# A change to a kernel

A Trainium2 kernel in raw Bass. Each change is traced through the code before it is run; then its result is given, and at the end why.

## The inputs

From the reference program:

~~~python
D_MODEL = 1024
BATCH = 1
SEQ = 512
DEPTH = 1
F32 = jnp.float32
CHUNK = 64
N_BRANCH = 4
BRANCH_WIDTH = D_MODEL
EPS = 1e-6
SSM_HEAD_DIM = 64
SSM_HEADS = BRANCH_WIDTH // SSM_HEAD_DIM
SSM_GROUPS = 4
SSM_STATE = 128
SSM_CONV = 4
SSM_XBC = BRANCH_WIDTH + 2 * SSM_GROUPS * SSM_STATE
LRU_BLOCKS = 16
LRU_BLOCK = BRANCH_WIDTH // LRU_BLOCKS
LRU_CONV = 4
LRU_C = 8.0
RET_HEADS = 8
RET_QK_DIM = 64
RET_V_DIM = BRANCH_WIDTH // RET_HEADS
RET_QK = RET_HEADS * RET_QK_DIM
ROPE_BASE = 10000.0
RWKV_HEAD = 64
RWKV_HEADS = BRANCH_WIDTH // RWKV_HEAD
RWKV_W_LORA = 64
RWKV_A_LORA = 64
RWKV_G_LORA = 128
RWKV_IN = 3 * BRANCH_WIDTH + RWKV_W_LORA + RWKV_A_LORA + RWKV_G_LORA
RWKV_LN_EPS = 64e-5
D_FF = 256 * ((8 * D_MODEL // 3 + 255) // 256)
FFN_CONV = 3
IN_SPLITS = (BRANCH_WIDTH, SSM_XBC, SSM_HEADS,
             BRANCH_WIDTH, BRANCH_WIDTH,
             RET_QK, RET_QK, BRANCH_WIDTH, BRANCH_WIDTH,
             RWKV_IN,
             N_BRANCH * D_MODEL)
def setup_inputs(seed=0):
    out = dict(first_inputs(seed))
    for name, value in second_inputs(seed + 1).items():
        if name != "x":
            out[name + "_2"] = value
    return out
def setup_inputs(seed=0):
    import zlib
    import numpy as np
    out = dict(_drawn_inputs(seed))
    spreads = {}
    factors = {'c_2': 8.0,
     'ctx_2': 8.0,
     'c_ctx_2': 8.0,
     'w_mod_2': 8.0,
     'b_mod_2': 8.0,
     'norm_mix_2': 8.0,
     'norm_ffn_2': 8.0,
     'w_in_2': 8.0,
     'conv_qkv_2': 8.0,
     'a_log_2': 8.0,
     'dt_bias_2': 8.0,
     'gdn_norm_2': 8.0,
     'na_rpb_2': 8.0,
     'w_out_2': 8.0,
     'w_router_2': 8.0,
     'w_gate_2': 8.0,
     'w_up_2': 8.0,
     'w_down_2': 8.0}
    for name, (base, spread) in spreads.items():
        noise = np.random.default_rng([zlib.crc32(name.encode()), seed]).standard_normal(out[name].shape)
        drawn = base * np.exp(spread * noise) if base else spread * noise
        out[name] = __import__('jax').numpy.asarray(drawn.astype(out[name].dtype))
    for name, factor in factors.items():
        out[name] = (out[name] * factor).astype(out[name].dtype)
    return out
~~~

## The kernel

This version passes the check below. Parts that the changes do not touch are left out, as marked.

~~~python
from contextlib import ExitStack
import numpy as np
import concourse.bass as bass
from concourse import mybir
F32 = mybir.dt.float32
ALU = mybir.AluOpType
ACT = mybir.ActivationFunctionType
AX = mybir.AxisListType
P = 128
D = 1024
KT = D // P
T = 512
TT = T // P
# ... lines 14 to 20 left out
H_PL = 0
MRG_PL = 8
RING_PL = 16
RING = 6
WORK = RING_PL + 2 * RING
PAIRS = 8
# ... lines 27 to 36 left out
_n = 0
for _name, _k in COLS:
# ... lines 39 to 45 stand in the diff
          ("fold", 16),
          ("flip", 128), ("every16", 128),
          ("strictC", 64), ("inclC", 64), ("levelC", 6 * 64), ("identC", 64), ("swap", 128),
          ("strictTC", 64), ("inclTC", 64), ("levelTC", 6 * 64)]
CONST_AT = {}
_n = 0
for _name, _k in CONSTS:
    CONST_AT[_name] = _n
    _n += _k
NCONST = _n
def consts():
    c = np.zeros((P, NCONST), np.float32)
    def put(name, a):
        c[:a.shape[0], CONST_AT[name]:CONST_AT[name] + a.shape[1]] = a
    i = np.arange(P)
    put("ident", np.eye(P))
    put("ones", np.ones((P, P)))
# ... lines 63 to 68 stand in the diff
    rot = np.zeros((P, P), np.float32)
    for b in (0, 64):
# ... lines 71 to 73 left out
    put("rot", rot)
# ... lines 75 to 96 left out
    both = lambda m: np.concatenate([m[:64, :64], m[:64, :64]], axis=0).astype(np.float32)
# ... lines 98 to 105 left out
    put("every16", np.tile((i % 16 != 0).astype(np.float32), (P, 1)))
    return c
def ret_tables():
    lg = np.log1p(-np.exp2(-5.0 - np.arange(8)))
# ... lines 110 to 121 left out
        self.sem, self.n = sem, 0
# ... lines 123 to 126 left out
class Core:
    def __init__(self, nc, ctx, dram):
        self.nc, self.ctx, self.dram = nc, ctx, dram
        self.phases = None
        self.arena = self.sb("arena", PLANES * T)
        self.params = self.sb("params", NCOLS)
# ... lines 133 to 138 stand in the diff
        self.pieces = 0
        self.ahead = 0
        self.plan, self.planned = [], 0
# ... lines 142 to 146 left out
        self.st_mul, self.st_cop, self.st_sumd, self.st_sump, self.st_asm, self.st_t = (
            self.sem(f"halves_{x}") for x in ("product", "copied", "sum_dve", "sum_pool", "assembled", "turned"))
# ... lines 149 to 156 left out
    def sb(self, name, n):
        return self.ctx.enter_context(self.nc.sbuf_tensor(name, [P, n], F32))
    def sem(self, name):
        s = (self.phases or self.ctx).enter_context(self.nc.semaphore(name))
        if self.phases:
            self.used.append(s)
        return s
# ... lines 164 to 171 left out
    def pl(self, i, n=1):
        return self.arena[:, i * T:(i + n) * T]
# ... lines 174 to 176 left out
    def const(self, name, n=None):
        a = CONST_AT[name]
        return self.cst[:, a:a + (n or dict(CONSTS)[name])]
    def bank(self, b):
        return self.ps[:, b, :]
# ... lines 182 to 185 left out
        def _(sp):
            for dst, src in moves:
                sp.dma_start(dst, src).then_inc(done, 16)
            sp.wait_ge(done, 16 * len(moves))
def plan(k, step, *args, ring=False, **more):
    k.plan.append((step, args, more, ring))
def run_plan(k):
    for n, (step, args, more, _) in enumerate(k.plan):
        if step is project_phase or step is down_phase or step is experts_phase or "fills" in more:
            following = []
            for later, a, extra, ring in k.plan[n + 1:]:
                if ring:
                    break
                if later is project_phase:
                    following = [p[0] for j in a[1] for p in j["pieces"]][:RING]
                    break
                if later is down_phase:
                    following = down_pieces(a[1])[:RING]
                    break
                if "fills" in extra:
                    following = [f[0] for f in extra["fills"]][:RING]
                    break
                if later is experts_phase:
                    following = [expert_source(k, *piece) for piece in expert_order()[:RING]]
# ... lines 210 to 228 left out
        for i, (src, _, _) in enumerate(self.fills):
# ... lines 230 to 238 left out
        for _ in range(min(count, KT * len(self.fills) - self.step)):
# ... lines 240 to 259 left out
def project_phase(k, jobs, following=(), beside=None, moves=(), ahead=None, side=None, halves=None, afterwards=None, tail=None):
# ... lines 261 to 420 left out
                        nc.vector.tensor_tensor(dst, src, j["gate"], ALU.mult).then_inc(k.dve_evac, 1)
                    else:
                        nc.vector.tensor_tensor(j["gate"], src, j["gate"], ALU.mult).then_inc(k.dve_evac, 1)
                        dve.wait_ge(k.dve_evac, evac[i][1])
                        link(nc.vector.tensor_tensor(dst, dst, j["gate"], ALU.add))
# ... lines 426 to 428 left out
                    nc.vector.scalar_tensor_tensor(out=dst, in0=src, scalar=j["scale"], in1=j["add"], op0=ALU.mult,
                                                   op1=ALU.add).then_inc(k.dve_evac, 1)
# ... lines 431 to 447 left out
def down_phase(k, jobs, planes, turned, sums, copies, following=(), beside=None, tail=None):
# ... lines 449 to 491 left out
        bank, h = (6, u % 2) if n == "P4" else (3 * (u % 2) + i // 2, i % 2)
# ... lines 493 to 499 left out
        def _(sp):
            for i, src in enumerate(pieces):
                g = piece0 + i
                if i < k.ahead:
                    continue
                if g >= RING:
                    sp.wait_ge(k.piece_done, g - RING + 1)
                sp.dma_start(slot(g)[:, :src.shape[-1]], src).then_inc(k.loaded[g % RING], 16)
            load_following(k, sp, following)
# ... lines 509 to 547 left out
        def _(act):
            for u in range(PAIRS_):
                act.wait_ge(*product(NP * u + NP - 1, "P2"))
                if u >= 1:
                    act.wait_ge(*evac(2 * u - 1))
                nc.scalar.activation(c1, half(u, "P1"), ACT.Copy).then_inc(copied, 1)
                if tail is not None:
                    for c in (2 * u, 2 * u + 1):
                        act.wait_ge(*evac(c))
                        tail.square(act, c)
# ... lines 558 to 641 left out
def fast_phase(k, jobs, h, following=(), beside=None, moves=(), ahead=None, afterwards=None, tail=None, side=None):
# ... lines 643 to 693 left out
    turned = lambda u, n: (k.st_t, t0 + 4 * u["set"] + 1 + ("T1", "T3", "T2", "T4").index(n))
# ... lines 695 to 711 left out
        before = splits[u["s"] - 1] if u["s"] else None
# ... lines 713 to 736 left out
    with nc.Block() as block:
# ... lines 738 to 760 left out
        def _(pool):
            if beside is not None:
                beside(pool)
            if h.pool:
                for n in ("S1", "S3"):
                    sum_op(pool, nc.gpsimd, splits[0], n, k.st_sump)
                for u in splits[1:]:
                    sum_op(pool, nc.gpsimd, u, "S1", k.st_sump)
                    sum_op(pool, nc.gpsimd, u, "S3", k.st_sump)
            if afterwards is not None:
                afterwards(pool)
# ... lines 772 to 864 left out
        def _(act):
# ... lines 866 to 900 left out
            late = None
# ... lines 902 to 987 left out
                        nc.vector.tensor_tensor(dst, src, j["gate"], ALU.mult).then_inc(k.dve_evac, 1)
                    else:
                        nc.vector.tensor_tensor(j["gate"], src, j["gate"], ALU.mult).then_inc(k.dve_evac, 1)
                        dve.wait_ge(*j["evac"])
                        link(nc.vector.tensor_tensor(dst, dst, j["gate"], ALU.add))
                elif j.get("scale") is not None:
                    nc.vector.scalar_tensor_tensor(out=dst, in0=src, scalar=j["scale"], in1=j["add"], op0=ALU.mult,
                                                   op1=ALU.add).then_inc(k.dve_evac, 1)
# ... lines 996 to 1063 left out
    def __init__(self, k, src, dst, weight, scratch, bank=7, n=T, shift=None, early=False, squares=KT):
# ... lines 1065 to 1095 left out
        ins = self.k.nc.tensor.matmul(self.sums, self.k.const("ones"), self.sq(c), start=(c == 0), stop=(c == KT - 1), skip_group_check=True)
# ... lines 1097 to 1116 left out
        self.k, self.planes, self.gates, self.weight = k, planes, gates, weight
        self.sq = lambda c: k.pl(scratch + c)
        self.rows = k.pl(scratch + 4)[0:4, :]
    def begin(self):
        self.squared, self.summed, self.inverse, self.root, self.spread, self.used, self.ready = (
            self.k.sem(f"ln_{x}") for x in ("squared", "summed", "inverse", "root", "spread", "used", "ready"))
# ... lines 1123 to 1147 left out
            k.nc.tensor.matmul(k.bank(6 + c % 2), k.const("sel")[0:4, c * P:(c + 1) * P], self.rows, start=True, stop=True).then_inc(self.spread, 1)
# ... lines 1149 to 1198 left out
        self.k, self.last, self.first, self.acc, self.turned, self.weights, self.ffn_weight = k, last, first, acc, turned, weights, ffn_weight
# ... lines 1200 to 1219 left out
            ins = k.nc.tensor.transpose(k.bank(6)[:, t * P:(t + 1) * P], self.turned[:, t * P:(t + 1) * P], k.const("ident"))
# ... lines 1221 to 1240 left out
        g, row = n % 4, n // 4
        ins = k.nc.tensor.matmul(out[32 * g:32 * g + 32, :], wide[:, 3 - row:35 - row], k.pl(acc + n), start=(row == 0), stop=(row == 3),
                                 skip_group_check=True)
# ... lines 1244 to 1281 left out
    ones = k.pl(w + 30)[0:48, :]
# ... lines 1283 to 1295 left out
    y_ok, y_out = k.sem("m_y_ok"), k.sem("m_y_out")
# ... lines 1297 to 1299 left out
        def _(sp):
            fill.sync(sp, following)
# ... lines 1302 to 1342 left out
                ins = nc.tensor.transpose(k.bank(6)[0:48, i * P:(i + 1) * P], dta[:, i, :], k.const("ident"))
# ... lines 1344 to 1346 left out
                ins = nc.tensor.transpose(k.bank(5)[:, 16 * i:16 * i + 16], rel[0:16, OFF[i]:OFF[i] + P], k.const("ident")[0:16, 0:16])
# ... lines 1348 to 1353 left out
                    ins = nc.tensor.transpose(k.bank(n % 2)[:, c * P:(c + 1) * P], k.pl(xs + 4 * part + c)[:, i * P:(i + 1) * P], k.const("ident"))
# ... lines 1355 to 1381 left out
                                ins = nc.tensor.matmul(out, k.const("sel")[rows, h * P:(h + 1) * P], rel[rows, lo:hi], start=True, stop=True)
# ... lines 1383 to 1399 left out
        def _(pool):
            for c in range(8):
                pool.wait_ge(y_out, c + 1)
                k.pool_chain(pool, nc.gpsimd.tensor_tensor(k.pl(y0 + c), k.pl(y0 + c), k.pl(z + c), ALU.mult))
# ... lines 1404 to 1442 left out
                        link(nc.vector.tensor_tensor(diag(cb(c // 2)), diag(cb(c // 2)), k.const("causal").unsqueeze(1).broadcast_to([P, TT, P]), ALU.mult))
# ... lines 1444 to 1448 left out
def lru_phase(k, gate, xc, r, i, th, fills=(), following=()):
    nc = k.nc
    pl = k.pl
    p8, m8, s0, s1, s2 = (k.small[:, 8 * n:8 * n + 8] for n in range(5))
    e_ready, e_done, p_ok = k.sem("l_e_ready"), k.sem("l_e_done"), k.sem("l_p_ok")
    a_ok, q_ok, s_ok = k.sem("l_a_ok"), k.sem("l_q_ok"), k.sem("l_s_ok")
    x_ok, h_ok = k.sem("l_x_ok"), k.sem("l_h_ok")
# ... lines 1456 to 1458 left out
        def _(sp):
            fill.sync(sp, following)
        @block.tensor
        def _(pe):
            fill.products(pe, KT * len(fills))
        @block.gpsimd
        def _(pool):
            for c in range(8):
                nc.gpsimd.tensor_tensor(pl(i + c), pl(i + c), pl(xc + c), ALU.mult).then_inc(x_ok, 1)
            for c in range(8):
                pool.wait_ge(h_ok, c + 1)
                k.pool_chain(pool, nc.gpsimd.tensor_tensor(pl(gate + c), pl(gate + c), pl(xc + c), ALU.mult))
        @block.scalar
        def _(act):
            act.wait_ge(e_ready, 1)
            nc.scalar.activation(s1, s0, ACT.Exp).then_inc(e_done, 1)
            act.wait_ge(p_ok, 1)
            for c in range(8):
                nc.scalar.activation(pl(th + c), pl(r + c), ACT.Tanh, scale=p8[:, c:c + 1]).then_inc(a_ok, 1)
                nc.scalar.activation(pl(r + c), pl(r + c), ACT.Exp, scale=m8[:, c:c + 1]).then_inc(a_ok, 1)
            for c in range(8):
                act.wait_ge(q_ok, c + 1)
                nc.scalar.activation(pl(th + c), pl(th + c), ACT.Sqrt).then_inc(s_ok, 1)
            for i in range(len(fills)):
                fill.evict(act, i, ACT.Sigmoid)
        @block.vector
        def _(dve):
            link = lambda ins: k.dve_chain(dve, ins)
            link(nc.vector.tensor_scalar(p8, k.col("lru_lam", 0, 8), -1.0, None, ALU.mult))
            softplus_steps(k, dve, None, p8, s0, s1, s2, e_done, e_ready, 0)
            link(nc.vector.tensor_scalar(m8, p8, -8.0, None, ALU.mult))
            nc.vector.tensor_scalar(p8, p8, 8.0, None, ALU.mult).then_inc(p_ok, 1)
            for c in range(8):
                dve.wait_ge(a_ok, 2 * c + 2)
                dve.wait_ge(x_ok, c + 1)
                link(nc.vector.tensor_tensor(pl(xc + c), pl(r + c), pl(r + c), ALU.mult))
                nc.vector.scalar_tensor_tensor(out=pl(th + c), in0=pl(xc + c), scalar=1.0, in1=pl(th + c), op0=ALU.add, op1=ALU.mult).then_inc(q_ok, 1)
            for c in range(8):
                dve.wait_ge(s_ok, c + 1)
                link(nc.vector.tensor_tensor(pl(i + c), pl(i + c), pl(th + c), ALU.mult))
                nc.vector.tensor_tensor_scan(pl(xc + c), pl(r + c), pl(i + c), 0.0, ALU.mult, ALU.add).then_inc(h_ok, 1)
    k.ahead = len(following)
def head_norm_steps(k, block, y, sq, rows, heads, eps, tag, finish, start=0):
    nc = k.nc
    pl = k.pl
    two = heads == 16
    width = 64 if two else P
    msum, cen, sqd, vsum, inv, root, spread, used = (k.sem(f"{tag}_{s}") for s in ("msum", "cen", "sqd", "vsum", "inv", "root", "spread", "used"))
# ... lines 1507 to 1509 left out
    def _(pe):
        for c in range(8):
            if c >= 2:
                pe.wait_ge(cen, c - 1)
            nc.tensor.matmul(k.bank(c % 2), k.const("headsum" if two else "ones"), pl(y + c), start=True, stop=True).then_inc(msum, 1)
        for c in range(8):
            pe.wait_ge(sqd, c + 1)
            lhs = two_[:, 14 - 2 * c:30 - 2 * c] if two else one[:, 7 - c:15 - c]
            ins = nc.tensor.matmul(k.bank(2)[0:heads, :], lhs, pl(sq + c), start=(c == 0), stop=(c == 7))
        ins.then_inc(vsum, 1)
        pe.wait_ge(root, 1)
        for c in range(8):
            if c >= 2:
                pe.wait_ge(used, c - 1)
            lhs = k.const("pairsel")[0:16, c * P:(c + 1) * P] if two else k.const("sel")[0:8, c * P:(c + 1) * P]
            nc.tensor.matmul(k.bank(c % 2), lhs, v, start=True, stop=True).then_inc(spread, 1)
    @block.scalar
    def _(act):
        for c in range(8):
            act.wait_ge(cen, c + 1)
            nc.scalar.activation(pl(sq + c), pl(y + c), ACT.Square).then_inc(sqd, 1)
        act.wait_ge(inv, 1)
        nc.scalar.activation(v, v, ACT.Sqrt).then_inc(root, 1)
    @block.vector
    def _(dve):
        link = lambda ins: k.dve_chain(dve, ins)
        for c in range(8):
            dve.wait_ge(msum, c + 1)
            nc.vector.scalar_tensor_tensor(out=pl(y + c), in0=k.bank(c % 2), scalar=-1.0 / width, in1=pl(y + c), op0=ALU.mult, op1=ALU.add).then_inc(cen, 1)
        dve.wait_ge(vsum, 1)
        link(nc.vector.tensor_scalar(v, k.bank(2)[0:heads, :], 1.0 / width, eps, ALU.mult, ALU.add))
        nc.vector.reciprocal(v, v).then_inc(inv, 1)
        for c in range(8):
            dve.wait_ge(spread, c + 1)
            dve.wait_ge(cen, 8)
            nc.vector.tensor_tensor(pl(y + c), k.bank(c % 2), pl(y + c), ALU.mult).then_inc(used, 1)
            dve.wait_ge(used, c + 1)
            finish(dve, link, c)
def ret_phase(k, q, kk, v, g, y, cos, sin, table, w):
    nc = k.nc
    pl = k.pl
    rot_ok, roted = k.sem("r_rot_ok"), k.sem("r_roted")
    s_ok, d_ok, y_ok, y_out = k.sem("r_s_ok"), k.sem("r_d_ok"), k.sem("r_y_ok"), k.sem("r_y_out")
# ... lines 1553 to 1602 left out
        def _(act):
            for h in range(8):
                act.wait_ge(y_ok, h + 1)
                nc.scalar.activation(pl(y + h), k.bank(6 + h % 2), ACT.Copy).then_inc(y_out, 1)
# ... lines 1607 to 1612 left out
    pl = k.pl
    sq = lambda c: pl(w + c)
    squared, summed, rooted, made, used = (k.sem(f"v_{s}") for s in ("squared", "summed", "rooted", "made", "used"))
    rows = pl(norm)[0:16, :]
# ... lines 1617 to 1619 left out
        def _(pe):
            for c in range(8):
                pe.wait_ge(squared, c + 1)
                ins = nc.tensor.matmul(k.bank(6)[0:16, :], pair[:, 14 - 2 * c:30 - 2 * c], sq(c), start=(c == 0), stop=(c == 7))
            ins.then_inc(summed, 1)
            for n in range(16):
                if n >= 6:
                    pe.wait_ge(used, n - 5)
                nc.tensor.matmul(k.bank(n % 6), pl(weights + 2 * (n % 2), 2)[:, (n // 2) * P:(n // 2 + 1) * P], pl(lora), start=True, stop=True).then_inc(made, 1)
        @block.scalar
        def _(act):
            for c in range(8):
                nc.scalar.activation(sq(c), pl(kk + c), ACT.Square, scale=k.col("rwkv_k_k", c)).then_inc(squared, 1)
            act.wait_ge(summed, 1)
            nc.scalar.activation(rows, k.bank(6)[0:16, :], ACT.Sqrt).then_inc(rooted, 1)
            for n in range(16):
                act.wait_ge(made, n + 1)
                dst, bias = (pl(sg + n // 2), "rwkv_w0") if n % 2 == 0 else (pl(a + n // 2), "rwkv_a0")
                nc.scalar.activation(dst, k.bank(n % 6), ACT.Sigmoid, bias=k.col(bias, n // 2)).then_inc(used, 1)
        @block.vector
        def _(dve):
            dve.wait_ge(rooted, 1)
            k.dve_chain(dve, nc.vector.tensor_scalar(rows, rows, 1e-12, None, ALU.max))
            k.dve_chain(dve, nc.vector.reciprocal(rows, rows))
def rwkv_core_phase(k, r, kk, v, sg, a, norm, hs, w, last=()):
    nc = k.nc
    pl = k.pl
    at_plane = [w + n for n in range(16)] + [MRG_PL + n for n in range(8)] + [RING_PL + n for n in range(12)]
    own = lambda n: pl(at_plane[n])
    LT, LM, X, XT, Y = (lambda p, n=n: own(5 * (p % 2) + n) for n in range(5))
# ... lines 1650 to 1654 left out
    S = lambda n: ST[:, (n % 4) * P:(n % 4 + 1) * P]
# ... lines 1656 to 1665 left out
    strict, incl, ident = k.const("strictC"), k.const("inclC"), k.const("identC")
# ... lines 1667 to 1669 left out
    before = lambda p: k.small[:, EC - 1 + 8 * p:EC + 7 + 8 * p].rearrange("p (i q) -> p i q", q=2)
# ... lines 1671 to 1676 left out
    B_BANKS = [(3,), (2,), (3,), (2,), (2, 3), (3,), (2,), (3,), (2,), (2, 3), (2, 3), (2, 3)]
# ... lines 1678 to 1683 left out
    cen_ok, sq_ok, inv_ok, root_ok, norm_ok, turned, weighed, rk_ok, bonus_in, bonus_ok, added = (
        k.sem(f"w_{s}") for s in ("cen_ok", "sq_ok", "inv_ok", "root_ok", "norm_ok", "turned", "weighed", "rk_ok", "bonus_in", "bonus_ok", "added"))
    cum_ok, exp_ok, spread, kap_ok, mixed_ok, ec_ok, pool_ok = (
        k.sem(f"w_p_{s}") for s in ("cum_ok", "exp_ok", "spread", "kap_ok", "mixed_ok", "ec_ok", "pool_ok"))
# ... lines 1688 to 1714 left out
        def _(sp):
            sp.wait_ge(b_made, PAIRS * len(B))
            for n, (src, _) in enumerate(last):
                sp.dma_start(slot(n), src).then_inc(gate_in[n], 16)
# ... lines 1719 to 2145 left out
        def _(dve):
            for step in steps:
                k.dve_chain(dve, step())
# ... lines 2149 to 2179 left out
        def _(sp):
            for m, (h, i) in enumerate(heads):
                if m >= 4:
                    sp.wait_ge(s_used, m - 3)
                sp.dma_start(B(m)[:, 0:2 * P], k.dram["rpb"][h, i]).then_inc(b_in[m % 4], 16)
# ... lines 2185 to 2265 left out
        def _(pool):
            for m in range(2 * UNITS):
                pool.wait_ge(r_ok, m + 1)
                nc.gpsimd.tensor_scalar(Sx(m), Sx(m), total(m), None, ALU.mult).then_inc(p_ok, 1)
# ... lines 2270 to 2294 left out
class GdnColumns:
# ... lines 2296 to 2343 left out
    def dve(self, dve):
        nc, k, ab, arr = self.k.nc, self.k, self.ab, self.arr
        g, beta, gc, s, na, back, rows, sums16, ends = self.g, self.beta, self.cum, self.s, self.na, self.back, self.rows, self.sums16, self.ends
# ... lines 2347 to 2366 left out
        late = rows.rearrange("p (q b t) -> p q b t", b=4, t=16)[:, :, 1:4, :]
# ... lines 2368 to 2387 left out
class GdnSide:
# ... lines 2389 to 2408 left out
    def pe(self, pe, i):
        k, nc = self.k, self.k.nc
        one, sel = k.const("onecol"), k.const("sel")
# ... lines 2412 to 2527 left out
def gdn_phase(k, q, kv, ctx_kv, cp, y, planes, late, fills):
# ... lines 2529 to 2536 left out
    A_SET = [take(5) for _ in range(2)]
    LT, LM, X, XT, Y = (lambda g, n=n: A_SET[g % 2][n] for n in range(5))
# ... lines 2539 to 2553 left out
    rows = lambda z: slice(64 * z, 64 * z + 64)
# ... lines 2555 to 2561 left out
    ident, identC = k.const("ident"), k.const("identC")
# ... lines 2563 to 2584 left out
    def steps(b, beat):
        found = []
# ... lines 2587 to 2625 left out
    with nc.Block() as block:
        @block.sync
        def _(sp):
            sp.wait_ge(xv_ok, 2 * 4 + 2)
            sp.wait_ge(lm_ok, 5 * 4 + 5)
            sp.wait_ge(*out_at("QK", 5))
            for n, (src, _, _) in enumerate(fills):
                sp.dma_start(fill_planes[n], src).then_inc(fill_in, 16)
# ... lines 2634 to 2789 left out
        def _(act):
# ... lines 2791 to 2829 left out
            def result(u, n):
                m = 4 * u + n
                act.wait_ge(o_ok, m - 3)
                for d in range(2):
                    o = P * (first_tile(2 * u + d) + tile_at(n, d)) + 64 * half_at(n, d)
                    nc.scalar.activation(pl(y, 4).rearrange("p (h t) -> p h t", h=4)[:, :, o:o + 64], heads(k.bank(5 + d)[:, 0:256]), ACT.Copy).then_inc(o_out, 1)
            for b in range(BLOCKS):
                for beat in range(BEATS):
# ... lines 2838 to 2846 left out
                    if 1 <= b < GROUPS + 1:
                        for s in a_steps(beat):
                            if s[0] == "Y":
# ... lines 2850 to 2853 left out
                                nc.scalar.activation(Y(g), k.bank(A.index(s) % 2), ACT.Copy).then_inc(a_act, 1)
        @block.gpsimd
        def _(pool):
# ... lines 2857 to 2870 left out
            for b in range(BLOCKS):
                for beat in range(BEATS):
                    u, n = chunk(b, beat), beat // 4
                    if u is not None and beat % 4 == 0:
                        m = 4 * u + n
                        pool.wait_ge(st_ok, 2 * m + 2)
                        for d in range(2 if m < 11 else 0):
                            c = columns(C_END + 48 * half_at(n, d), 2 * u + d)[:, tile_at(n, d), :]
                            tt(heads(SG(d)), heads(S(m, d)), c.unsqueeze(2).broadcast_to([P, 4, P])).then_inc(sg_ok, 1)
                    if b < GROUPS:
# ... lines 2881 to 2892 left out
                        elif beat == 8:
# ... lines 2894 to 2896 left out
                            tt(eight(XT(g)), eight(LT(g)), mask8(level(g, 0))).then_inc(low_ok, 1)
# ... lines 2898 to 2905 left out
                    if 2 <= b < GROUPS + 2:
                        g = b - 2
                        e = 2 * lats_before(g)
                        if lat(g) and beat in (9, 13):
# ... lines 2910 to 2914 left out
                            tt(heads(DIAGE), ident.unsqueeze(1).broadcast_to([P, 4, P]), by_head(C_EGC, g, ti)).then_inc(diage_ok, 1)
# ... lines 2916 to 2920 left out
        def _(dve):
# ... lines 2922 to 2951 left out
            def scaled(g):
# ... lines 2953 to 2955 left out
                tt(quad(XV), quad(XT(g)), by_cell(C_BETA, g)).then_inc(xv_ok, 1)
                if g >= 1:
                    dve.wait_ge(m_made, made_at("W", g - 1))
                tt(quad(XK), quad(XT(g)), by_cell(C_BE, g)).then_inc(xv_ok, 1)
            def start(g):
                dve.wait_ge(low_ok, g + 1)
                tt(eight(XT(g)), mask8(identC), eight(XT(g)), ALU.subtract).then_inc(xt0_ok, 1)
# ... lines 2963 to 3001 left out
            for b in range(BLOCKS):
                for beat in range(BEATS):
# ... lines 3004 to 3022 left out
                    for i in fills_ended(b, beat):
# ... lines 3024 to 3030 stand in the diff
    mx, sm = k.small[:, 0:4], k.small[:, 4:8]
    m8 = k.small[0:E, 8:16]
    ones = k.pl(msk + 1)[0:E, :]
    W, M = k.pl(work)[0:E, :], k.pl(msk)[0:E, :]
    htv = k.pl(ht, 8).rearrange("p (i c) -> p i c", i=TT)
    l_ok, sub_ok, e_ok, a_ok, t_ok, s_ok, back, h_ok, h_out = (
        k.sem(f"t_{x}") for x in ("l_ok", "sub_ok", "e_ok", "a_ok", "t_ok", "s_ok", "back", "h_ok", "h_out"))
    bc = lambda x: x.unsqueeze(2).broadcast_to([P, TT, E])
    by_token = k.bank(2)[:, 0:TT * E].rearrange("p (i e) -> p i e", e=E)
# ... lines 3040 to 3046 stand in the diff
            dve.wait_ge(l_ok, 1)
            link(nc.vector.tensor_reduce(mx, by_token, AX.X, ALU.max))
            nc.vector.tensor_tensor(lg, by_token, bc(mx), ALU.subtract).then_inc(sub_ok, 1)
            dve.wait_ge(e_ok, 1)
# ... lines 3051 to 3056 stand in the diff
                link(nc.vector.max(m8, W))
                link(nc.vector.match_replace(W, m8, W, -1.0))
            link(nc.vector.tensor_scalar(M, W, -1.0, None, ALU.is_equal))
            link(nc.vector.memset(ones, 1.0))
            link(nc.vector.tensor_tensor_scan(W, ones, M, 0.0, ALU.mult, ALU.add))
# ... lines 3062 to 3066 left out
        def _(act):
            act.wait_ge(sub_ok, 1)
            nc.scalar.activation(lg, lg, ACT.Exp).then_inc(e_ok, 1)
            for n in range(8):
                act.wait_ge(h_ok, n + 1)
                nc.scalar.activation(htv[:, n // 2, (n % 2) * 512:(n % 2) * 512 + 512], k.bank(4 + n % 4), ACT.Copy).then_inc(h_out, 1)
        @block.tensor
        def _(pe):
# ... lines 3075 to 3077 left out
            pe.wait_ge(a_ok, 1)
# ... lines 3079 to 3081 left out
            for n in range(8):
                if n >= 4:
                    pe.wait_ge(h_out, n - 3)
# ... lines 3085 to 3099 left out
def expert_source(k, m, e, q):
    return k.dram[m][e, q * P:(q + 1) * P, :]
def spare_slots(k, spare):
    k.spare = spare
# ... lines 3104 to 3112 stand in the diff
    order = expert_order()
    EARLY = RING + len(k.spare_in)
    SLOTS = EARLY + len(late)
    late_in = [k.sem(f"e_late_in{i}") for i in range(len(late))]
    def slot(g):
# ... lines 3118 to 3124 stand in the diff
            return k.loaded[(base + n) % RING], 16 * ((base + n) // RING + 1 + turn)
# ... lines 3126 to 3143 stand in the diff
        @block.sync
        def _(sp):
            for i, (m, e, q) in enumerate(order):
# ... lines 3147 to 3152 stand in the diff
            for c in range(KT):
                sp.wait_ge(*norm.ready_at(c))
                sp.dma_start(out[c * P:(c + 1) * P, :], norm.dst(c)).then_inc(k.out_done, 16)
            sp.wait_ge(k.out_done, 16 * KT)
# ... lines 3157 to 3181 stand in the diff
                    pe.wait_ge(sc_out, 8 * min(u, PAIRS - 2))
                    pe.wait_ge(t_out, u)
                for f in range(8):
                    ins = nc.tensor.transpose(k.bank(4 + f // 4)[:, (f % 4) * P:(f % 4 + 1) * P], H(u)[:, f * P:(f + 1) * P], k.const("ident"))
# ... lines 3186 to 3191 stand in the diff
                if c >= back or u >= 1:
# ... lines 3193 to 3200 stand in the diff
                        pe.wait_ge(hid_ok, p)
                    pe.wait_ge(x_out, 2 * p + 2)
                    for b in (0, 2):
                        for q in range(8):
# ... lines 3205 to 3212 left out
                            g += 2
# ... lines 3214 to 3225 stand in the diff
                    u = p - 1
                    if p == PAIRS:
                        turn(u)
                    pe.wait_ge(t_out, u + 1)
# ... lines 3230 to 3236 stand in the diff
                        for f in range(2):
# ... lines 3238 to 3247 left out
                if p == PAIRS + 1:
                    for c in range(8):
                        scatter(p - 2, c)
                        if c >= 3:
# ... lines 3252 to 3267 stand in the diff
                    act.wait_ge(y_ok, u - 1)
                nc.scalar.activation(HT(u)[:, 0:512], k.bank(4), ACT.Copy)
# ... lines 3270 to 3283 stand in the diff
                        act.wait_ge(t_ok, p - 1)
                    for f in range(2):
                        nc.scalar.activation(H(p)[:, f * 512:f * 512 + 512], k.bank(f), ACT.Silu).then_inc(silu_ok, 1)
                if p >= 1:
                    u = p - 1
                    act.wait_ge(y_ok, u + 1)
                    nc.scalar.activation(Y(u)[:, 0:512], k.bank(6), ACT.Copy)
                    nc.scalar.activation(Y(u)[:, 512:1024], k.bank(7), ACT.Copy).then_inc(y_out, 1)
            norm.act(act)
        @block.vector
# ... lines 3294 to 3310 stand in the diff
                        dve.wait_ge(sc_ok, 8 * u + c + 1)
                        if u >= 1:
# ... lines 3313 to 3318 stand in the diff
                        h = H(p)[:, f * 512:f * 512 + 512]
                        ins = nc.vector.tensor_tensor(h, h, k.bank(2 + f), ALU.mult)
                    ins.then_inc(hid_ok, 1)
            norm.dve(dve)
    k.pieces += len(order)
    k.ahead = 0
def mod_products(k, acc, parts, slots):
# ... lines 3326 to 3329 left out
    def gpsimd(pool):
        mod_in = [k.sem(f"mod_in{parts[0]}_{i}") for i in range(slots)]
        pool.wait_ge(k.c_ok, 2)
        for n in range(len(steps) + slots - 1):
            if n < len(steps):
                t, q = steps[n]
                pool.dma_start(w(n), k.dram["w_mod"][q * P:(q + 1) * P, t * COLS_:(t + 1) * COLS_]).then_inc(mod_in[n % slots], 16)
# ... lines 3337 to 3353 left out
def order(k, dr, out, stage):
    if True:
# ... lines 3356 to 3400 left out
        gates = [w + 22 + n for n in range(5)] + [bt, ct, bt + 1]
# ... lines 3402 to 3436 left out
        rr, kk, vv, sg, aa, lora, rows, w = WORK, WORK + 8, WORK + 16, WORK + 24, WORK + 32, WORK + 40, WORK + 42, WORK + 43
# ... lines 3438 to 3455 left out
        X = WORK
# ... lines 3457 to 3471 left out
        hid, tmp, acc = WORK + 18, WORK + 40, WORK + 41
# ... lines 3473 to 3489 left out
def second_block(k, dr, out, stage, X, dump, acc, last_norm):
    nc, pl = k.nc, k.pl
    H = lambda c: pl(H_PL + c)
    mod = lambda part, c, who=0: k.mods[:, 2 * (8 * part + c) + who:2 * (8 * part + c) + who + 1]
    mods = lambda part, who: k.mods[:, 16 * part + who:16 * part + 16:2]
    SH1, SC1, GT1, SH2, SC2, GT2 = range(6)
# ... lines 3496 to 3538 left out
    head_norm = HeadNorm(k, [pl(Y + c) for c in range(4)], [pl(GATE + c) for c in range(4)], k.col("gdn_norm_2"), H_PL)
    router_norm = Norm(k, lambda c: pl(X + c), H, lambda c: wf[:, c:c + 1], WORK + 8, shift=lambda c: mod(SH2, c), early=True)
    halves_of = lambda c: wtile(dr["w_out_2"], c) if c < 2 else [(dr["w_out_2"][c][:, 0:4 * P], 0, 4)]
    plan(k, project_phase, k, [job(halves_of(c), lambda q: pl(Y + q), "D", pl(X + c), scale=mod(GT1, c), add=pl(X + c)) for c in range(KT)],
         ahead=head_norm, tail=router_norm, beside=k.clear_retired)
    plan(k, k.reuse_retired)
# ... lines 3545 to 3559 stand in the diff
        return np.ascontiguousarray(w.reshape(kk // P, P, n // P, P).transpose(2, 1, 0, 3).reshape(n // P, P, kk))
# ... lines 3561 to 3614 left out
    def put(name, c):
        params[:c.shape[0], COL_AT[name]:COL_AT[name] + c.shape[1]] = c
    for name, n in COLS[:31]:
        if name == "ssm_d":
            put(name, cols(np.repeat(a[name][0], 64)))
        else:
            put(name, cols(np.ascontiguousarray(a[name]).reshape(-1)))
    put("ssm_dt_bias", np.tile(a["ssm_dt_bias"][0][None, :], (P, 1)))
    put("ssm_a_log", np.tile(a["ssm_a_log"][0][None, :], (P, 1)))
    put("gdn_a_log", np.tile(a["a_log_2"].reshape(1, 8), (P, 1)))
# ... lines 3625 to 3630 stand in the diff
    import concourse.bacc as _bacc
    from concourse import mybir as _mybir
    from concourse.bass_utils import run_bass_kernel_spmd as _run
    nc = _bacc.Bacc("TRN2", target_bir_lowering=False, num_devices=1)
    arrays, dr = {}, {}
# ... lines 3636 to 3641 stand in the diff
    r = _run(nc, [arrays], core_ids=[0])
    return _np.ascontiguousarray(r.results[0]["out_T"].T)[None]
~~~

## The check

Each version is built for the chip and then run in the instruction-level simulator with its race detector on. The run must end, and the outputs must be finite and agree with the reference within bounds. A version can fail by a data race, a semaphore race, a deadlock, NaN or inf, wrong values, a read of memory that it has not written, or a refusal by the build. The simulator fills memory that was never written with NaN and refuses most reads of bytes that still belong to an earlier tile. The race detector takes semaphore waits and drains, with what follows from them, as order. Queue order serves between TensorE's matmuls and transposes, except in the row-tile case below; on another engine it does not order a compute instruction's write after an earlier compute instruction's read, whatever the distance. It also counts as data races, when nothing orders them, two engines on one PSUM bank and 32-partition quadrant, reads included; two matmuls from different row tiles of one tiling mode into one bank and quadrant; and two Pool instructions in which different Q7 cores both read or both write the same 16 partitions, the cores being counted from each operand's start partition. A wait on an engine's compute instruction covers its earlier compute instructions. Most reads of SBUF or PSUM bytes last written under another tensor's name are refused, padding included.

## Change 1, to the kernel above

~~~diff
--- before.py
+++ after.py
@@ -39,7 +39,7 @@
     COL_AT[_name] = _n
     _n += _k
 NCOLS = _n
-CONSTS = [("ident", 128), ("ones", 128), ("causal", 128), ("headsum", 128), ("iota", 128),
+CONSTS = [("ident", 128), ("ones", 128), ("causal", 128), ("headsum", 128), ("iota", 128), ("tokid", 4),
           ("sel", 16 * 128), ("rot", 128), ("chunkstart", 512),
           ("pairsel", 1024), ("onecol", 15), ("paircol", 30),
           ("onewide", 36),
@@ -63,6 +63,7 @@
     put("causal", (i[:, None] <= i[None, :]).astype(np.float32))
     put("headsum", (i[:, None] // 64 == i[None, :] // 64).astype(np.float32))
     put("iota", np.tile(i.astype(np.float32), (P, 1)))
+    put("tokid", (i[:, None] + P * np.arange(TT)[None, :]).astype(np.float32))
     sel = np.zeros((16, 16, P), np.float32)
     sel[np.arange(16), np.arange(16), :] = 1.0
     put("sel", np.concatenate([sel.reshape(16, -1), np.zeros((16, 16 * P), np.float32), sel.reshape(16, -1)]))
@@ -133,6 +134,7 @@
         self.cst = self.sb("cst", NCONST)
         self.small = self.sb("small", 256)
         self.mods = self.sb("mods", 160)
+        self.rows = ctx.enter_context(nc.sbuf_tensor("rows", [P, PAIRS], mybir.dt.uint32))
         self.ps = ctx.enter_context(nc.psum_tensor("ps", [P, 8, 512], F32))
         self.loaded = [self.sem(f"loaded{i}") for i in range(RING)]
         self.piece_done = self.sem("piece_done")
@@ -3024,7 +3026,7 @@
                         _, x, scale = fills[i]
                         dve.wait_ge(fill_made, i + 1)
                         nc.vector.scalar_tensor_tensor(out=x, in0=k.bank(i % 2), scalar=scale, in1=x, op0=ALU.mult, op1=ALU.add).then_inc(fill_out, 1)
-def route_phase(k, logits, lg, aff, work, msk, slot_t, ht, loads):
+def route_phase(k, logits, lg, aff, work, msk, slot_t, ht, numbers, positions, loads):
     nc = k.nc
     E = 16
     rounds = 2 * T // E // 8
@@ -3040,7 +3042,12 @@
     with nc.Block() as block:
         @block.sync
         def _(sp):
+            k.positions_in, k.tokens_in = k.sem("positions_in"), k.sem("tokens_in")
+            sp.dma_start(positions, k.dram["positions"]).then_inc(k.positions_in, 16)
             loads(sp)
+            sp.wait_ge(h_out, 8)
+            for i in range(TT):
+                sp.dma_start(k.dram["tokens"][i * P:(i + 1) * P, :], htv[:, i, :]).then_inc(k.tokens_in, 16)
         @block.vector
         def _(dve):
             link = lambda ins: k.dve_chain(dve, ins)
@@ -3051,6 +3058,9 @@
             link(nc.vector.tensor_reduce(sm, lg, AX.X, ALU.add))
             link(nc.vector.reciprocal(sm, sm))
             nc.vector.tensor_tensor(lg, lg, bc(sm), ALU.mult).then_inc(a_ok, 1)
+            dve.wait_ge(a_ok, 1)
+            nc.vector.tensor_copy(numbers[:, :, :, 0], k.const("tokid").unsqueeze(2).broadcast_to([P, TT, PAIRS]))
+            nc.vector.tensor_copy(numbers[:, :, :, 1:3], lg.rearrange("p i (u e) -> p i u e", e=2))
             dve.wait_ge(t_ok, 1)
             link(nc.vector.tensor_copy(W, k.bank(0)[0:E, :]))
             for _ in range(rounds):
@@ -3104,9 +3114,9 @@
     def issue(sp):
         k.spare_in = [k.sem(f"spare_in{i}") for i in range(len(spare))]
         for i, piece in enumerate(expert_order()[RING:RING + len(spare)]):
-            sp.dma_start(k.pl(spare[i], 2), expert_source(k, *piece)).then_inc(k.spare_in[i], 16)
+            sp.dma_start(spare[i], expert_source(k, *piece)).then_inc(k.spare_in[i], 16)
     return issue
-def experts_phase(k, lg, slot_t, ht, sel, xe, hid, hid_t, ye, gt, x, scale, late, norm, out, following=()):
+def experts_phase(k, numbers, found, slot_t, ht, sel, xe, xt, hid, hid_t, ye, gt, x, scale, late, norm, out, following=()):
     nc = k.nc
     pl = k.pl
     base = k.pieces
@@ -3118,7 +3128,7 @@
         n = (g - base) % SLOTS
         if n < RING:
             return k.pl(RING_PL + 2 * ((base + n) % RING), 2)
-        return k.pl(k.spare[n - RING] if n < EARLY else late[n - EARLY], 2)
+        return k.spare[n - RING] if n < EARLY else k.pl(late[n - EARLY], 2)
     def loaded(g):
         n, turn = (g - base) % SLOTS, (g - base) // SLOTS
         if n < RING:
@@ -3126,18 +3136,22 @@
         return (k.spare_in[n - RING] if n < EARLY else late_in[n - EARLY]), 16 * (turn + 1)
     gu_ok, silu_ok, hid_ok, t_ok, t_out, y_ok, y_out = (k.sem(f"e_{s}") for s in ("gu_ok", "silu_ok", "hid_ok", "t_ok", "t_out", "y_ok", "y_out"))
     sc_ok, sc_out = k.sem("e_sc_ok"), k.sem("e_sc_out")
-    sel_ok, gate_ok, x_ok, x_out, g_ok, g_out = (k.sem(f"e_{s}") for s in ("sel_ok", "gate_ok", "x_ok", "x_out", "g_ok", "g_out"))
+    sel_ok, rows_ok, rows_out, token_in, x_ok, x_out, g_ok = (
+        k.sem(f"e_{s}") for s in ("sel_ok", "rows_ok", "rows_out", "token_in", "x_ok", "x_out", "g_ok"))
     norm.src_in = lambda eng, c: eng.wait_ge(sc_out, 8 * (PAIRS - 1) + c + 1)
     k.pieces_end = base + len(order)
     H = lambda p: pl(hid + 2 * (p % 2), 2)
     HT = lambda p: pl(hid_t + 2 * (p % 2), 2)
     Y = lambda u: pl(ye + 2 * (u % 3), 2)
     XE = lambda p: pl(xe + 2 * (p % 2), 2)
-    G = lambda p: pl(gt + p % 4)
+    G = lambda u: pl(gt + u % 2)
+    XT = pl(xt, 2)
+    row_bank = lambda p: k.bank(4 if p == 0 else 7)
+    row, gate = (lambda p, n=n: found[:, 2 * p + n:2 * p + n + 1] for n in range(2))
     sum_bank = lambda u, c: (4, 5, 0, 1)[c % 4] if u == PAIRS - 1 else 4 + c % 2
     htv = pl(ht, 8).rearrange("p (i c) -> p i c", i=TT)
     split = lambda ap: ap.rearrange("p (i e s) -> p i e s", i=TT, e=2)
-    SEL, SELG = pl(sel), pl(sel + 1)
+    SEL, positions = pl(sel), pl(sel + 1)
     iota = k.const("iota")[:, 0:64].unsqueeze(1).unsqueeze(1).broadcast_to([P, TT, 2, 64])
     of_pair = lambda t, p: t[:, :, 2 * p:2 * p + 2].unsqueeze(3).broadcast_to([P, TT, 2, 64])
     with nc.Block() as block:
@@ -3147,6 +3161,9 @@
                 g = base + i
                 if i < k.ahead or RING <= i < EARLY:
                     continue
+                if i == EARLY + 2:
+                    sp.wait_ge(x_ok, 2)
+                    sp.wait_ge(k.tokens_in, 16 * TT)
                 if i >= SLOTS:
                     sp.wait_ge(k.piece_done, g - SLOTS + 1)
                 sp.dma_start(slot(g), expert_source(k, m, e, q)).then_inc(loaded(g)[0], 16)
@@ -3157,25 +3174,29 @@
         @block.tensor
         def _(pe):
             g = base
-            def gather(p, c):
+            def gather(c):
                 if c == 0:
-                    pe.wait_ge(sel_ok, p + 1)
-                    if p >= 3:
-                        pe.wait_ge(y_out, p - 2)
-                    if p >= 1:
-                        pe.wait_ge(g_out, p)
-                        pe.wait_ge(x_out, 2 * p)
+                    pe.wait_ge(sel_ok, 1)
                 for i in range(TT):
                     ins = nc.tensor.matmul(k.bank(6 + c // 4)[:, (c % 4) * P:(c % 4 + 1) * P], htv[:, i, c * P:(c + 1) * P],
                                            SEL[:, i * P:(i + 1) * P], start=(i == 0), stop=(i == TT - 1))
                 if c % 4 == 3:
                     ins.then_inc(x_ok, 1)
-            def gates(p):
-                pe.wait_ge(gate_ok, p + 1)
-                pe.wait_ge(x_out, 2 * p + 1)
+            def number(p):
+                pe.wait_ge(sel_ok, p + 1)
+                if p >= 2:
+                    pe.wait_ge(y_out, p - 2)
                 for i in range(TT):
-                    ins = nc.tensor.transpose(k.bank(6)[:, i * P:(i + 1) * P], SELG[:, i * P:(i + 1) * P], k.const("ident"))
-                ins.then_inc(g_ok, 1)
+                    ins = nc.tensor.matmul(row_bank(p)[:, 0:3], SEL[:, i * P:(i + 1) * P], numbers[:, i, p, :], start=(i == 0), stop=(i == TT - 1))
+                ins.then_inc(rows_ok, 1)
+            def channels(p, n):
+                if n == 0:
+                    pe.wait_ge(token_in, 16 * p)
+                    if p >= 2:
+                        pe.wait_ge(y_out, p - 2)
+                for c in range(4 * n, 4 * n + 4):
+                    ins = nc.tensor.transpose(k.bank(6 + n)[:, (c % 4) * P:(c % 4 + 1) * P], XT[:, c * P:(c + 1) * P], k.const("ident"))
+                ins.then_inc(x_ok, 1)
             def turn(u):
                 pe.wait_ge(hid_ok, u + 1)
                 if u >= 1:
@@ -3186,6 +3207,7 @@
                 ins.then_inc(t_ok, 1)
             def scatter(u, c):
                 if c == 0:
+                    pe.wait_ge(g_ok, u + 1)
                     pe.wait_ge(y_out, u + 1)
                     pe.wait_ge(t_out, PAIRS if u == PAIRS - 2 else u + 1)
                 back = 4 if u == PAIRS - 1 else 2
@@ -3193,8 +3215,8 @@
                     pe.wait_ge(sc_out, 8 * u + max(c - back + 1, 0))
                 nc.tensor.matmul(k.bank(sum_bank(u, c)), Y(u)[:, c * P:(c + 1) * P], G(u), start=True, stop=True).then_inc(sc_ok, 1)
             for c in range(8):
-                gather(0, c)
-            gates(0)
+                gather(c)
+            number(0)
             for p in range(PAIRS + 2):
                 if p < PAIRS:
                     if p >= 1:
@@ -3214,12 +3236,12 @@
                             n = b // 2 * 8 + q
                             if p >= 2 and n < 8:
                                 scatter(p - 2, n)
-                            if p + 1 < PAIRS and n < 8:
-                                gather(p + 1, n)
-                            if p + 1 < PAIRS and n == 8:
-                                gates(p + 1)
+                            if p + 1 < PAIRS and n == 0:
+                                number(p + 1)
                             if p >= 1 and n == 10:
                                 turn(p - 1)
+                            if p + 1 < PAIRS and n in (13, 14):
+                                channels(p + 1, n - 13)
                     pe.wait_ge(k.piece_done, g)
                     nc.tensor.nop().then_inc(gu_ok, 1)
                 if 1 <= p <= PAIRS:
@@ -3230,7 +3252,6 @@
                     if u >= 1:
                         pe.wait_ge(y_out, u)
                     pe.wait_ge(x_out, 2 * min(u + 2, PAIRS))
-                    pe.wait_ge(g_out, min(u + 2, PAIRS))
                     for q in range(8):
                         pe.wait_ge(*loaded(g))
                         pe.wait_ge(*loaded(g + 1))
@@ -3252,16 +3273,19 @@
                             norm.add(pe, c - 3)
             for c in range(5, KT):
                 norm.add(pe, c)
+        @block.gpsimd
+        def _(pool):
+            pool.wait_ge(k.tokens_in, 16 * TT)
+            for p in range(1, PAIRS):
+                pool.wait_ge(rows_out, p + 1)
+                if p >= 2:
+                    pool.wait_ge(x_ok, 2 * p)
+                pool.indirect_dma_start(XT, None, k.dram["tokens"], bass.IndirectOffsetOnAxis(k.rows[:, p:p + 1], 0)).then_inc(token_in, 16)
         @block.scalar
         def _(act):
             def gathered(p, n):
                 act.wait_ge(x_ok, 2 * p + n + 1)
                 nc.scalar.activation(XE(p)[:, n * 512:n * 512 + 512], k.bank(6 + n), ACT.Copy).then_inc(x_out, 1)
-            def gates(p):
-                act.wait_ge(g_ok, p + 1)
-                if p >= 4:
-                    act.wait_ge(sc_ok, 8 * (p - 3))
-                nc.scalar.activation(G(p), k.bank(6), ACT.Copy).then_inc(g_out, 1)
             def turned(u):
                 act.wait_ge(t_ok, u + 1)
                 if u >= 2:
@@ -3270,14 +3294,12 @@
                 nc.scalar.activation(HT(u)[:, 512:1024], k.bank(5), ACT.Copy).then_inc(t_out, 1)
             gathered(0, 0)
             gathered(0, 1)
-            gates(0)
             for p in range(PAIRS + 1):
+                if p >= 1:
+                    turned(p - 1)
                 if p + 1 < PAIRS:
                     gathered(p + 1, 0)
                     gathered(p + 1, 1)
-                    gates(p + 1)
-                if p >= 1:
-                    turned(p - 1)
                 if p < PAIRS:
                     act.wait_ge(gu_ok, p + 1)
                     if p >= 2:
@@ -3294,17 +3316,27 @@
         def _(dve):
             def choose(p):
                 if p >= 1:
-                    dve.wait_ge(x_ok, 2 * p)
-                    dve.wait_ge(gate_ok, p)
+                    dve.wait_ge(rows_ok, p)
                 nc.vector.tensor_tensor(split(SEL), iota, of_pair(slot_t, p), ALU.is_equal).then_inc(sel_ok, 1)
-                dve.wait_ge(sel_ok, p + 1)
-                if p >= 1:
-                    dve.wait_ge(g_ok, p)
-                nc.vector.tensor_tensor(split(SELG), split(SEL), of_pair(lg, p), ALU.mult).then_inc(gate_ok, 1)
+            def read(p):
+                dve.wait_ge(rows_ok, p + 1)
+                nc.vector.tensor_copy(k.rows[:, p:p + 1], row_bank(p)[:, 0:1])
+                nc.vector.tensor_copy(row(p), row_bank(p)[:, 0:1])
+                nc.vector.tensor_copy(gate(p)[0:64, :], row_bank(p)[0:64, 1:2])
+                nc.vector.tensor_copy(gate(p)[64:128, :], row_bank(p)[64:128, 2:3]).then_inc(rows_out, 1)
+            def spread(u):
+                dve.wait_ge(rows_out, u + 1)
+                dve.wait_ge(k.positions_in, 16)
+                if u >= 2:
+                    dve.wait_ge(sc_ok, 8 * (u - 1))
+                nc.vector.tensor_scalar(G(u), positions, row(u), gate(u), ALU.is_equal, ALU.mult).then_inc(g_ok, 1)
             choose(0)
+            read(0)
             for p in range(PAIRS + 2):
                 if p + 1 < PAIRS:
                     choose(p + 1)
+                    if p < 2:
+                        read(p + 1)
                 if p >= 2:
                     u = p - 2
                     for c in range(8):
@@ -3313,6 +3345,10 @@
                             dve.wait_ge(sc_out, 8 * (u - 1) + c + 1)
                         nc.vector.scalar_tensor_tensor(out=k.pl(x + c), in0=k.bank(sum_bank(u, c)), scalar=scale(c), in1=k.pl(x + c),
                                                        op0=ALU.mult, op1=ALU.add).then_inc(sc_out, 1)
+                        if c == 0 and p + 1 < PAIRS:
+                            read(p + 1)
+                if 1 <= p <= PAIRS:
+                    spread(p - 1)
                 if p < PAIRS:
                     for f in range(2):
                         dve.wait_ge(silu_ok, 2 * p + f + 1)
@@ -3545,15 +3581,19 @@
     if stage == "x2":
         return dump(X)
     ht, ye, sel, xe, gt, hid = WORK + 16, WORK + 8, WORK + 14, WORK + 24, WORK + 28, WORK + 32
-    fill_spare = spare_slots(k, [MRG_PL + 2 * i for i in range(4)] + [WORK + 36 + 2 * i for i in range(11)])
+    unused = CONST_AT["sel"]
+    fill_spare = spare_slots(k, [pl(MRG_PL + 2 * i, 2) for i in range(4)] + [pl(WORK + 36 + 2 * i, 2) for i in range(11)]
+                             + [k.cst[:, a:a + D] for a in range(unused, NCONST - D + 1, D)])
+    numbers = k.small[:, 16:112].rearrange("p (i u n) -> p i u n", i=TT, u=PAIRS)
     logits = pl(WORK + 18)[0:16, :]
     lg = k.small[:, 128:192].rearrange("p (i e) -> p i e", e=16)
     slot_t = k.small[:, 192:256].rearrange("p (i e) -> p i e", e=16)
     plan(k, project_phase, k, [job([(dr["w_router"], 0, 8)], H, "A", logits, m=16)],
          ahead=router_norm)
-    plan(k, route_phase, k, logits, lg, WORK + 8, WORK + 9, WORK + 10, slot_t, ht, fill_spare)
+    plan(k, route_phase, k, logits, lg, WORK + 8, WORK + 9, WORK + 10, slot_t, ht, numbers, pl(sel + 1), fill_spare)
     final = Norm(k, lambda c: pl(X + c), lambda c: pl(X + c), lambda c: k.col("final_norm_2", c), ht)
-    plan(k, experts_phase, k, lg, slot_t, ht, sel, xe, hid, H_PL, ye, gt, X, lambda c: mod(GT2, c), [H_PL + 4, H_PL + 6], final, out)
+    plan(k, experts_phase, k, numbers, k.small[:, 112:128], slot_t, ht, sel, xe, gt + 2, hid, H_PL, ye, gt, X, lambda c: mod(GT2, c),
+         [H_PL + 4, H_PL + 6] + [ht + 2 * i for i in range(4)], final, out)
 def layout(a):
     def tiled(w):
         kk, n = w.shape
@@ -3625,6 +3665,7 @@
     put("gdn_dt_bias", np.tile(a["dt_bias_2"].reshape(1, 8), (P, 1)))
     d["params"] = params
     d["consts"] = consts()
+    d["positions"] = np.tile(np.arange(T, dtype=np.float32), (P, 1))
     return d
 def kernel(stage="all", **inputs):
     import numpy as _np
@@ -3636,6 +3677,7 @@
     for name, v in layout({n: _np.asarray(v) for n, v in inputs.items()}).items():
         arrays[f"in_{name}"] = v
         dr[name] = nc.dram_tensor(f"in_{name}", v.shape, _mybir.dt.from_np(v.dtype), kind="ExternalInput").ap()
+    dr["tokens"] = nc.dram_tensor("tokens", (T, D), _mybir.dt.float32, kind="Internal").ap()
     dr["spill"] = nc.dram_tensor("spill", (8, P, T), _mybir.dt.float32, kind="Internal").ap()
     out = nc.dram_tensor("out_T", (D, T), _mybir.dt.float32, kind="ExternalOutput").ap()
     program(nc, dr, out, stage)
~~~

### Trace

1. Inventory of the diff.
- CONSTS gains `tokid`, 4 columns before `sel`; `consts()` fills it with token numbers.
- `k.rows` is a new uint32 SBUF tensor, [128, 8].
- `route_phase` gains DMAs (`positions`, then `htv` into DRAM `tokens`) and two copies into `numbers`.
- `spare_slots` takes APs, and part of `cst` becomes piece slots.
- `experts_phase`: only pair 0 is gathered by matmul. Later pairs use `number`, `read`, an indirect DMA into `XT`, then `channels` transposes in banks 6 and 7. `gates` and SELG are gone; `spread` builds G on VectorE. ScalarE now runs `turned(p - 1)` before `gathered(p + 1, ...)`. The `g_out` wait is gone.
- `second_block`: plane assignments, and four `ht` slots in `late`. `layout` and `kernel` add `positions` and `tokens`.

2. Constants as slots. `sel` starts at 5*128+4 = 644. From there the sizes are 2048+128+512+1024+15+30+36+16+128+128+64+64+384+64+128+64+64+384 = 5281. The range gives 5 slots of 1024, so there are 20 spares, EARLY = 26 and SLOTS = 32. Does a printed expert step read an overwritten constant? `ident`, `ones`, `iota` and `tokid` all end by column 644. Some lines of the route and norm steps are left out; the printed ones use nothing later.

3. Small buffers. `numbers` is 16:112 = 96 = 4*8*3, `found` is 112:128 = 16 columns, and `lg` starts at 128. `m8` ends at 16. No overlap. `numbers[:, :, :, 0]` is [128,4,8], matching the broadcast of `tokid`; the lg view is [128,4,8,2]. `dve.wait_ge(a_ok, 1)` puts the lg write before the copy.

4. Planes: Y in WORK+8..13, SEL 14, positions 15, ht 16..23, XE 24..27, G 28..29, XT 30..31, H 32..35, spares from 36. They are disjoint. SBUF growth is 16+32 bytes per partition.

5. Could late pieces overwrite `ht` while it is read? The first such piece is i = 28 = EARLY+2, after `x_ok` 2 (both halves of `gather`) and `tokens_in` 64 (all four DMAs landed). Both readers are finished.

6. Numbers and gates. `number(p)` contracts 512 tokens, 128 per matmul, into 128 slots by 3 columns. Slots 0..63 take column 1 and 64..127 take column 2, which fits the `(i e s)` layout. `spread` compares positions with the slot's token and multiplies by its gate, the same matrix as the removed transpose. Two fp32 pointer scalars share a dtype, as the Trainium skill's Vector operand page asks.

7. XT. For p = 1 the DMA waits `rows_out` 2; for p = 2 also `x_ok` 4, after `channels(1, 1)`; for p = 7, `x_ok` 14. `channels` waits `token_in` 16*p, and DMA p is not issued until DMA p-1 has been consumed, so the counts cannot mix. The DRAM read follows `tokens_in` 64. The order is sound.

8. Does the new loop deadlock? At p = 0 `read(1)` needs `rows_ok` 2, from `number(1)` at n = 0, which needs `sel_ok` 2 from `choose(1)`. Pool then fills XT and `channels(1, ...)` runs at n = 13 and 14. ScalarE's iteration 0 waits for these before silu(0), and TensorE then proceeds to `gu_ok`. At p = 2, `read(3)` comes after the c = 0 sum, while TensorE issues `scatter(0, 0)` and then `number(3)`; `spread(0)` was done at p = 1. No cycle appears.

9. Bank 7 under `number`. At p = 1, `number(2)` follows `x_out` 4, so `gathered(1, 1)` has left bank 7. At p = 2, `number(3)` waits `y_out` 1, so bank 7's Y(0) is out. `channels` writes bank 7 only after `token_in`, hence after `rows_out` and the read. Bank 4 in `number(0)` is read before `hid_ok` 1, which `turn(0)` waits for. These orders hold.

10. Banks 6 and 7 between `channels(p + 1)` and the down products. TensorE at p = 1 issues `channels(2, 0)` and `channels(2, 1)` at n = 13 and 14, bringing `x_ok` to 6. ScalarE must copy them out with `gathered(2, 0)` and `gathered(2, 1)`, bringing `x_out` to 6. TensorE then enters the down part with u = 0, whose result is read by `nc.scalar.activation(Y(u)[:, 0:512], k.bank(6), ACT.Copy)` and its bank 7 twin, so it lands in banks 6 and 7.

11. Which wait holds those matmuls until `x_out` is 6? The printed ones are `pe.wait_ge(t_out, u + 1)` = 1, `y_out` only for u >= 1, and `pe.wait_ge(x_out, 2 * min(u + 2, PAIRS))` = 4. The value 4 was already required at the start of p = 1 by `2 * p + 2`. It covers pairs 0 and 1, not 2.

12. Could `t_out` supply it? Before the change ScalarE ran `gathered(p + 1, ...)` and `gates(p + 1)` first and `turned(p - 1)` after, so `t_out` 1 covered the copies of pair 2. Now `turned(p - 1)` precedes them: `t_out` 1 arrives before `gathered(2, 0)` starts. `turn(0)` is issued at n = 10, before the transposes at 13 and 14, so it can be evacuated early.

13. Do the piece waits help? `loaded(g)` comes from DMAs released by `piece_done`, by `x_ok` 2 or by `tokens_in`; none depends on pair 2's copies. `piece_done` and `gu_ok` are TensorE's own. The matmul lines after `for f in range(2):` are left out, but the printed waits before the first down product do not contain the order.

14. Middle and last trips. At p = 4, u = 3, the wait is `x_out` 10 while pair 5 needs 12; `y_out` 3 stems from ScalarE's iteration 3, before `gathered(5, ...)`. At p = 6, u = 5, the wait is 14 against 16. At p = 7 no further pair is in the banks. So p = 1 to 6 are all open.

15. Consequence. The PSUM page of the Trainium skill says a TensorE write and a ScalarE read in one bank and quadrant need a semaphore between them and are not arbitrated. Here the matmul also overwrites the very bytes that should become XE(2), so wrong values are possible too, but the missing order exists on any timing.

16. Weighing. Gather, token table, gates and slot reuse are ordered by their own waits. The moved `turned` removed the only order between ScalarE's copies of `channels(p + 1)` and the down matmuls in banks 6 and 7. The forecast is a data race on PSUM, met first at p = 1.

Verdict before the run: it fails with a data race (chance of passing: 6 in 100).

### Result

The version failed with a data race.

~~~text
PsumBankConflict: PSUM bank conflict (core 0): PE WRITE(ps) and the earlier Activation READ(ps) both use PSUM bank 6, partitions 0-31, and nothing orders them: the earlier instruction is Activation instruction #968 and engine PE is only synchronized with Activation instructions through #967.
Prior Instruction I-26230 : ACT Activation wait:S[e_x_ok]>=5 out=[dt.float32@arena_set+26624:[[46080, 128], [1, 512]]] in=[dt.float32@ps_set+3072:[[4096, 128], [1, 512]], 0, 1, 0] func=ActivationFunctionType.Copy  update:S[e_x_out]++1
Current Instruction I-24834 :  PE Matmult wait:S[loaded0]>=864 out=[dt.float32@ps_set+3072:[[4096, 64], [1, 512]]] in=[dt.float32@arena_set+13312:[[46080, 128], [1, 512]], dt.float32@arena_set:[[46080, 128], [1, 64]]] start_tensor_calc=True stop_tensor_calc=False tile_size=(128, 64) tile_position=(0, 0) 
~~~

## Trying a fix

Steps 10 to 12 hold the fault. The message's `e_x_ok` >= 5 marks Activation #968 as `gathered(2, 0)`, reading bank 6; PE's first down matmul of u = 0 writes it while synchronized only through #967. The missing count is `x_out` 6, that is `2 * min(u + 3, PAIRS)`, before the down products.

~~~diff
--- before.py
+++ after.py
@@ -3252,5 +3252,5 @@
                     if u >= 1:
                         pe.wait_ge(y_out, u)
-                    pe.wait_ge(x_out, 2 * min(u + 2, PAIRS))
+                    pe.wait_ge(x_out, 2 * min(u + 3, PAIRS))
                     for q in range(8):
                         pe.wait_ge(*loaded(g))
~~~

At trip p the wait becomes 2 * (p + 2), covering both halves of pair p + 1 in banks 6 and 7, capped at 16. No cycle follows: ScalarE reaches those copies after `turned(p - 1)`, and they need only transposes and `turn` already issued by TensorE, with VectorE and Pool fed by `number(p + 1)`. Bank 7 and the XE, XT and G reuse keep their own waits. The remaining risk is a fault in the address or slot changes that the race hid. Chance of passing: 86 in 100.

The patched version passed the check.

The pass confirms that the raised wait supplies the missing order at every trip, and that no second fault was hidden behind the race for this check; the patched version was not run on a chip. It cures the fault and keeps all of the change, the earlier `turned(p - 1)` included. It gives up only the start of the down products before pair p + 1 is copied out, which was the race itself. By the printed lines, moving `turned(p - 1)` back behind the copies would order them too, through `t_out`, but it would take back that part of the change; it was not run.

## Why change 1 failed

The deciding rule is that two engines on one PSUM bank and 32-partition quadrant need an order between them; it stands in the check's description and in the Trainium skill's PSUM page. Before the change `gathered(p + 1, ...)` preceded `turned(p - 1)` on ScalarE, so the wait on `t_out` also covered the copies out of banks 6 and 7. By that page a chip is harmed too if the accesses overlap: `PSUM_COLLISION` and wrong reads. The matmul also overwrites bytes still to be copied to `XE(2)`.

The trace in hindsight. The forecast was right. Steps 10 to 12 decided it, and they hold. Recounted: 5281 constant columns after 644, 5 slots, SLOTS 32, and `x_out` 10 against 12 at p = 4 and 14 against 16 at p = 6. Step 2 rests partly on left-out users of the constants, and step 13 on left-out matmul lines. The patched version, which changes only this wait, settles for the checker the doubts closed in steps 5 to 9 (slot reuse, `XT`, deadlock, bank 7).

To carry over. When an engine's steps are reordered, as `turned` was moved ahead of `gathered`, list every wait elsewhere that covered the moved-past instructions only through the old order. Then recount, for each PSUM bank or buffer that is reused, whether the remaining semaphore values reach the last access that must come first.
